# A change to a kernel

A Trainium2 kernel in raw Bass. Each change is traced through the code before it is run; then its result is given, and at the end why.

## The inputs

From the reference program:

~~~python
D_MODEL = 1024
BATCH = 1
SEQ = 256
DEPTH = 2
DEC_BATCH = 8
DEC_SEQ = 16
PAST_LEN = 256
CHUNK = 64
N_HEADS = 16
HEAD_DIM = D_MODEL // N_HEADS
D_FF = 2816
CONV_K = 31
N_A = DEPTH // 2
N_B = DEPTH - N_A
N_SUB = 3
ALPHA = float((2 * DEPTH) ** 0.25)
BETA = float((8 * DEPTH) ** -0.25)
Q_BLOCK = 128
LN_EPS = 1e-5
kernel_name = 'yoco_conformer_fox_stream_step'
_drawn_inputs = setup_inputs
def setup_inputs(seed: int = 0) -> dict:
    key = jax.random.key(seed)
    ks = jax.random.split(key, 40)
    n = lambda i, shape, s: jax.random.normal(ks[i], shape, jnp.float32) * s
    D = D_MODEL
    return {
        'x_prompt': n(0, (BATCH, SEQ, D), 1.0),
        'x_sample': n(1, (DEC_BATCH, DEC_SEQ, D), 1.0),
        'cache_conv': n(2, (N_A, DEC_BATCH, CONV_K - 1, D), 0.5),
        'cache_k': n(3, (DEC_BATCH, PAST_LEN, N_HEADS, HEAD_DIM), 1.0),
        'cache_v': n(4, (DEC_BATCH, PAST_LEN, N_HEADS, HEAD_DIM), BETA),
        'cache_logf': jax.nn.log_sigmoid(3.0 + n(5, (DEC_BATCH, PAST_LEN, N_HEADS), 1.0)),
        'c_prompt': n(6, (BATCH, D), 1.0),
        'c_sample': n(7, (DEC_BATCH, D), 1.0),
        'w_ada': n(8, (DEPTH, D, N_SUB * 3 * D), 0.1 * D ** -0.5),
        'b_ada': n(9, (DEPTH, N_SUB * 3 * D), 0.01),
        'ln_g': 1.0 + n(10, (DEPTH, N_SUB, D), 0.01),
        'ln_b': n(11, (DEPTH, N_SUB, D), 0.01),
        'ffn_w_gate': n(12, (DEPTH, 2, D, D_FF), D ** -0.5),
        'ffn_w_up': n(13, (DEPTH, 2, D, D_FF), D ** -0.5),
        'ffn_w_down': n(14, (DEPTH, 2, D_FF, D), BETA * D_FF ** -0.5),
        'pw1_w': n(15, (N_A, D, 2 * D), D ** -0.5),
        'pw1_b': n(16, (N_A, 2 * D), 0.01),
        'dw_w': n(17, (N_A, CONV_K, D), CONV_K ** -0.5),
        'dw_b': n(18, (N_A, D), 0.01),
        'conv_ln_g': 1.0 + n(19, (N_A, D), 0.01),
        'conv_ln_b': n(20, (N_A, D), 0.01),
        'pw2_w': n(21, (N_A, D, D), BETA * D ** -0.5),
        'pw2_b': n(22, (N_A, D), 0.01),
        'w_ada_kv': n(23, (D, 2 * D), 0.1 * D ** -0.5),
        'b_ada_kv': n(24, (2 * D,), 0.01),
        'w_k': n(25, (D, D), D ** -0.5),
        'w_v': n(26, (D, D), BETA * D ** -0.5),
        'w_f': n(27, (D, N_HEADS), D ** -0.5),
        'b_f': jnp.linspace(1.0, 6.0, N_HEADS, dtype=jnp.float32) + n(28, (N_HEADS,), 0.01),
        'w_q': n(29, (N_B, D, D), D ** -0.5),
        'w_o': n(30, (N_B, D, D), BETA * D ** -0.5),
    }
def setup_inputs(seed=0):
    import zlib
    import numpy as np
    out = dict(_drawn_inputs(seed))
    spreads = {}
    factors = {'cache_logf': 8.0,
     'b_ada': 3.721,
     'pw1_b': 5.351,
     'dw_b': 8.0,
     'conv_ln_g': 8.0,
     'conv_ln_b': 8.0,
     'pw2_b': 7.823,
     'b_ada_kv': 3.964}
    for name, (base, spread) in spreads.items():
        noise = np.random.default_rng([zlib.crc32(name.encode()), seed]).standard_normal(out[name].shape)
        drawn = base * np.exp(spread * noise) if base else spread * noise
        out[name] = __import__('jax').numpy.asarray(drawn.astype(out[name].dtype))
    for name, factor in factors.items():
        out[name] = (out[name] * factor).astype(out[name].dtype)
    return out
~~~

## The kernel

This version passes the check below. Parts that the changes do not touch are left out, as marked.

~~~python
from contextlib import ExitStack
import numpy as np
import concourse.bass as bass
from concourse import mybir
F32 = mybir.dt.float32
F32R = mybir.dt.float32r
ALU = mybir.AluOpType
ACT = mybir.ActivationFunctionType
AX = mybir.AxisListType
P = 128
D = 1024
KT = D // P
# ... lines 13 to 29 left out
RING = 4
DOWN_K = ((0, 8), (8, 7), (15, 7))
FFN_UNITS = 2 * FT + 3 * KT
# ... lines 33 to 38 left out
U_K = U_FFN1 + FFN_UNITS
U_V = U_K + KT
U_FFN2 = U_V + KT
# ... lines 42 to 82 left out
def build_program(nc, W, ADA0, ADA, par_d, con_d, x_d, c_d, conv_d, cw_d, kt_d, v_d, lf_d, wf_d,
                  y_o, kT_o, v_o, lf_o, conv_o, ncp_d, ncs_d):
    with ExitStack() as ctx:
# ... lines 86 to 232 left out
        FFN_M = [M_S0, M_S2, M_S3, M_S5]
        FFN_U = [U_FFN0, U_FFN1, U_FFN2, U_FFN3]
        FFN_LN = [0, 3, 4, 6]
        FFN_SUB = [0, 2, 3, 5]
        FFN_ADA = [(0, 5, 1), (15, 5, 2), (25, 3, 0), (36, 0, 0)]
        FFN_GAP = [(6, 7, 8), (22, 23, 24), (28, 29, 30), ()]
        B_CONV, B_CONV_GAP, B_PW2_GAP, B_ATT, B_O_GAP = 9, (10, 11), (12, 13, 14), 31, (34, 35)
        JP, JS = 16, 16
        def streams(ap):
            return ap.rearrange("p k (b t) -> p k b t", b=DB)
        def job(kind, i, j):
            return 4 * i + j + (JP if kind == "s" else 0)
        def earlier(kind, i, j):
            if j >= 0:
                return kind, i, j
            if isinstance(i, int) and i == 0:
                return None if kind == "p" else ("p", JP // 4 - 1, j + 4)
            return kind, i - 1, j + 4
        def width(kind, j):
            return P * (1 + j % 2) if kind == "p" else NK
        def window(ap, q):
            return (ap[:, q:q + SEQ],
                    ap[:, HIST + SEQ:UROW].rearrange("p (b t) -> p b t", b=DB)[:, :, q:q + DS])
        def over_tokens(ap, k):
            return ap.unsqueeze(3).to_broadcast([P, k, DB, DS])
        def piece_tile(place):
            return piece_at[place[:-1]][:, int(place[-1])]
        def eaten(q):
            return 2 + q + 1
        def last_in(places, s):
            return eaten(max(4 * b + kq for b in s for kq in range(4) if PLACES[b][kq][0] in places))
        def shifted_rows(queue, d, t):
            for g in range(4):
                queue.dma_start(u4[32 * t:32 * t + 32, d % 3, g, 0:UR], uF[32 * g:32 * g + 32, d, t:t + UR])\
                    .then_inc(u4_in[d % 3], 16)
        block = ctx.enter_context(nc.Block())
        @block.sync
        def _(sp):
            def w_unit(n, slot, wait=True):
                if wait:
                    sp.wait_ge(w_lo, n - (RING - 1))
                sp.dma_start(raw[:, slot, :], W[n]).then_inc(w_in[slot], 16)
            def w_units(n, count, wait=True):
                for j in range(count):
                    w_unit(n + j, j % RING, wait)
            def piece(s, kq):
                place, before = PLACES[s][kq], PIECE_USES[4 * s + kq][1]
                if before is not None and place[:3] == "raw":
                    sp.wait_ge(a_mm, eaten(before))
                sp.dma_start(piece_tile(place), ADA[4 * s + kq]).then_inc(piece_in[place], 16)
            def loop_piece(s, kq):
                sp.wait_ge(a_mm, 4 * s + kq + 1)
                sp.dma_start(araw[:, kq % 2], ADA[4 * s + kq]).then_inc(piece_in[RAW4[kq]], 16)
            def ffn(fi):
# ... lines 287 to 300 stand in the diff
                    return
                gap = FFN_GAP[fi]
                for m in range(24):
                    t, late = divmod(m - 3, 3)
                    if late == 0 and 0 <= t < 2 * n_down:
                        piece(s + n_up + t // 2, 2 * (t % 2))
                        piece(s + n_up + t // 2, 2 * (t % 2) + 1)
                    elif late == 0 and t == 2 * n_down:
                        piece(gap[0], 0)
                        piece(gap[0], 1)
                    if m == 9:
                        sp.wait_ge(w_used, u + 44)
                    if 10 <= m < 12:
                        piece(gap[0], m - 8)
                    elif 12 <= m < 16:
                        piece(gap[1], m - 12)
                    w_unit(u + 48 + m, m % RING)
                sp.wait_ge(w_used, u + FFN_UNITS)
                for kq in range(4):
                    piece(gap[2], kq)
            sp.dma_start(craw[:], c_d).then_inc(c_in, 16)
            sp.dma_start(par[:], par_d).then_inc(par_in, 16)
            sp.dma_start(con[:], con_d).then_inc(con_in, 16)
            for p, c in enumerate(FIRST):
                for j in range(2):
                    sp.dma_start(land[:, c, j], ADA0[2 * c + j]).then_inc(land_in[c], 16)
                if p == 1:
                    sp.dma_start(z[:], x_d).then_inc(x_in, 16)
                    w_units(U_FFN0, RING, wait=False)
            ffn(0)
            sp.dma_start(wf[:], wf_d).then_inc(wf_in, 16)
            sp.wait_ge(mean_ok, 1)
            sp.dma_start(conv_in[:], conv_d).then_inc(convc_in, 16)
            def load_taps(d):
                sp.dma_start(taps4[:, d % 2], cw_d[d].rearrange("p (q c) -> p q c", q=QUADS))\
                    .then_inc(taps_in[d % 2], 16)
            def conv_tile(d):
                sp.wait_ge(u_done, 2 + d + 1)
                if d > 2:
                    sp.wait_ge(cv_mm, d - 2)
                for t in range(2):
                    shifted_rows(sp, d, t)
                if d > 1:
                    sp.wait_ge(cv_mm, d - 1)
                    load_taps(d)
            load_taps(0)
            load_taps(1)
            piece(B_CONV, 0)
            piece(B_CONV, 1)
            for i in range(4):
                w_units(U_PW1 + RING + RING * i, RING)
                for d in (2 * i - 1, 2 * i):
                    if d >= 0:
                        conv_tile(d)
                if i == 2:
                    piece(B_CONV, 2)
                    piece(B_CONV, 3)
                elif i == 3:
                    piece(B_CONV_GAP[0], 0)
                    piece(B_CONV_GAP[0], 1)
            w_units(U_PW2 + RING, RING)
            conv_tile(KT - 1)
            sp.wait_ge(w_used, U_PW2)
            for s, kq in ((0, 2), (0, 3), (1, 0), (1, 1), (1, 2), (1, 3)):
                piece(B_CONV_GAP[s], kq)
            sp.wait_ge(convst_ok, 1)
            sp.dma_start(conv_o, conv_st[:]).then_inc(conv_out, 16)
            for kq in range(4):
                piece(B_PW2_GAP[0], kq)
            for kq in range(4):
                piece(B_PW2_GAP[1], kq)
            sp.wait_ge(conv_out, 16)
            for kq in range(4):
                piece(B_PW2_GAP[2], kq)
            ffn(1)
            sp.wait_ge(a_mm, last_in("H", FFN_GAP[1]))
            sp.dma_start(lfS[:, :, 0:PAST], lf_d).then_inc(lf_in, 16)
            w_units(U_K + RING, RING)
            sp.wait_ge(ncum_done, NG)
            sp.dma_start(ncs_d, lfS[:]).then_inc(nc_out, 16)
            sp.dma_start(ncp_d, lfP[:]).then_inc(nc_out, 16)
            sp.dma_start(lf_o, lf_n[:]).then_inc(nc_out, 16)
            w_units(U_V, 3 * RING)
            sp.wait_ge(kf_done, KT)
            sp.dma_start(kT_o, kF[:]).then_inc(kv_out, 16)
            sp.wait_ge(vs_done, 6)
# ... lines 387 to 392 stand in the diff
            sp.wait_ge(xa_done, 5 * KT)
            def prompt_k(pr, s):
                sp.dma_start(KP[:, s], kT_o[:, pr, 0:SEQ]).then_inc(kp_in[s], 16)
                sp.dma_start(ncP[:, s], ncp_d[bass.ds(2 * pr, 2), :].rearrange("(a h) s -> a h s", a=1))\
                    .then_inc(kp_in[s], 16)
            def prompt_v(pr, s):
                sp.dma_start(VP[:, s], v_o[0:SEQ, bass.ds(P * pr, P)].rearrange("(t p) n -> p t n", p=P))\
                    .then_inc(vp_in[s], 16)
            def stream_k(b, s):
                sp.dma_start(KTb[:, s], kt_d[b]).then_inc(sk_in[s], 16)
                sp.dma_start(ncS[:, s], ncs_d[:, b, :]).then_inc(sk_in[s], 16)
            def stream_v(b, s):
                sp.dma_start(Vb[:, s], v_d[b].rearrange("(t p) n -> p t n", p=P)).then_inc(sv_in[s], 16)
                sp.dma_start(Vn[:, s], v_o[bass.ds(SEQ + DS * b, DS), :]).then_inc(sv_in[s], 16)
            def next_k(b, s):
                sp.wait_ge(s_mm, JP + 2 * b - 2)
                stream_k(b, s)
            def next_v(b, s):
                sp.wait_ge(pv_mm, JP + 2 * b - 2)
                stream_v(b, s)
            for s in range(2):
                prompt_k(s, s)
                prompt_v(s, s)
            sp.dma_start(Kn[:], kT_o[:, :, SEQ:T]).then_inc(kn_in, 16)
            w_units(U_O, RING)
            stream_k(0, 0)
            stream_k(1, 1)
# ... lines 420 to 427 stand in the diff
                piece(B_ATT + i, 2)
                piece(B_ATT + i, 3)
                if i > 0:
                    sp.wait_ge(pv_mm, 4 * i)
                    prompt_v(2 * i + 1, 1)
                sp.wait_ge(s_mm, 4 * i + 4)
                prompt_k(2 * i + 3, 1)
                if i < 2:
                    piece(B_ATT + i + 1, 0)
                    piece(B_ATT + i + 1, 1)
                sp.wait_ge(pv_mm, 4 * i + 2)
                prompt_v(2 * i + 2, 0)
            sp.wait_ge(pv_mm, 12)
            prompt_v(7, 1)
            next_k(2, 0)
            next_k(3, 1)
            next_v(2, 0)
            with sp.Fori(1, 3) as i:
                next_k(2 * i + 2, 0)
                next_v(2 * i + 1, 1)
                next_k(2 * i + 3, 1)
                next_v(2 * i + 2, 0)
            next_v(7, 1)
            w_units(U_O + RING, RING)
            piece(B_O_GAP[0], 0)
            piece(B_O_GAP[0], 1)
            sp.wait_ge(o_done, JP + JS)
            for s, kq in ((0, 2), (0, 3), (1, 0), (1, 1), (1, 2), (1, 3)):
                piece(B_O_GAP[s], kq)
            ffn(3)
            for g in range(4):
                sp.wait_ge(y_done, g + 1)
                sp.dma_start(y_o[:, 2 * g:2 * g + 2], z[:, 2 * g:2 * g + 2]).then_inc(fin_out, 16)
            sp.wait_ge(fin_out, 64)
            sp.wait_ge(conv_out, 16)
        @block.gpsimd
        def _(pool):
            g = nc.gpsimd
            g.memset(qbd[:], 0.0).then_inc(init_pool, 1)
            def center(n, q):
                pool.wait_ge(cs_done, n + 1)
                if q == 2:
                    pool.wait_ge(xa_done, KT * (n + (n == 0)))
                if q == 0:
                    g.tensor_tensor(z[:, 0, :], z[:, 0, :], cS[:], ALU.subtract).then_inc(y0_done, 1)
                else:
                    ks = slice(2 * q, 2 * q + 2)
                    g.tensor_tensor(xa[:, ks, :], xa[:, ks, :], cS[:].unsqueeze(1).to_broadcast([P, 2, T]),
                                    ALU.subtract).then_inc(xcp_done, 1)
            def add_tile(n, k):
                pool.wait_ge(z_ready, 2 + KT * n + k + 1)
                if k == 2:
                    g.tensor_tensor(zs[:], z[:, 1, :], z[:, 2, :], ALU.add).then_inc(ys_done, 1)
                elif k > 2:
                    pool.wait_ge(ys_done, 5 * n + k - 2)
                    g.tensor_tensor(zs[:], zs[:], z[:, k, :], ALU.add).then_inc(ys_done, 1)
            def add_square(n, k):
                pool.wait_ge(sq_done, KT * n + k + 1)
                if k == 1:
                    g.tensor_tensor(sqs[:], sqb[:, 0], sqb[:, 1], ALU.add).then_inc(sqs_done, 1)
                else:
                    pool.wait_ge(sqs_done, 6 * n + k - 1)
                    g.tensor_tensor(sqs[:], sqs[:], sqb[:, k % 2], ALU.add).then_inc(sqs_done, 1)
            def sums(n):
                for q in (0, 2, 3):
                    center(n, q)
                for k in range(1, KT - 1):
                    add_tile(n, k)
                    add_square(n, k)
            def modulate(mi):
                n, _, _, kv = MODS[mi]
                dst = kv32 if mi in (3, 4) else h32
                if mi > 0:
                    pool.wait_ge(ab_done, mi)
                for k0, nk in PARTS:
                    ks = slice(k0, k0 + nk)
                    if mi == 0:
                        pool.wait_ge(ab0_done, k0 // 2 + 1)
                    if n >= 0:
                        pool.wait_ge(zn_done, KT * n + k0 + nk)
                    else:
                        pool.wait_ge(x_in, 16)
                    dd = streams(dst[:, ks, SEQ:T])
                    g.tensor_tensor(dd, streams(z[:, ks, SEQ:T]),
                                    over_tokens(Am[:, mi % 2, ks, 1:NG], nk), ALU.mult).then_inc(hs1_done, nk)
                    pool.wait_ge(hs1_done, KT * mi + k0 + nk)
                    g.tensor_tensor(dd, dd, over_tokens(Bm[:, mi % 2, ks, 1:NG], nk), ALU.add)\
                        .then_inc(hs_done, nk)
            def residual(e):
                for k in range(KT):
                    c = e * KT + k
                    g.tensor_scalar(xa[:, k, :], z[:, k, :], gA[:, c:c + 1], bA[:, c:c + 1],
                                    ALU.mult, ALU.add).then_inc(xa_done, 1)
            modulate(0)
# ... lines 522 to 527 stand in the diff
            for k in range(KT):
# ... lines 529 to 535 stand in the diff
                add_tile(1, k)
                add_square(1, k)
            for k in range(KT):
                g.tensor_copy(conv_st[:, k, 0:HIST], uF[:, k, SEQ:SEQ + HIST])
                op = g.tensor_copy(conv_st[:, k, HIST:].rearrange("p (b t) -> p b t", b=DB),
                                   uF[:, k, HIST + SEQ:UROW].rearrange("p (b t) -> p b t", b=DB)[:, :, DS:DS + HIST])
            op.then_inc(convst_ok, 1)
            sums(2)
            modulate(2)
            residual(2)
            sums(3)
            modulate(3)
            pool.wait_ge(f_mm, 1)
            pool.wait_ge(hl_done, 8 * M_KV + 8)
            modulate(4)
            residual(3)
            sums(4)
            modulate(5)
            residual(4)
            def pair_q(pr, s):
                for hh in range(2):
                    rows = slice(HD * hh, HD * hh + HD)
                    g.tensor_copy(qP[rows, s, hh, :], q32[rows, pr, 0:SEQ]).then_inc(qp_done, 1)
                    pool.wait_ge(qp_done, 2 * pr + hh + 1)
            def block_q(b, s):
                g.tensor_copy(knS[:, s], Kn[:, :, bass.ds(DS * b, DS)]).then_inc(qbd_done, 1)
                pool.wait_ge(qbd_done, 3 * b + 1)
                for hh in range(2):
                    rows = slice(HD * hh, HD * hh + HD)
                    g.tensor_copy(qbd[rows, s, :, DS * hh:DS * hh + DS], q32[rows, :, bass.ds(SEQ + DS * b, DS)])\
                        .then_inc(qbd_done, 1)
                    pool.wait_ge(qbd_done, 3 * b + hh + 2)
            g.memset(qP[:], 0.0).then_inc(init_pool, 1)
            pool.wait_ge(init_pool, 2)
            for s in range(2):
                pool.wait_ge(q_done, s + 1)
                pair_q(s, s)
            pool.wait_ge(q_done, KT)
            pool.wait_ge(kn_in, 16)
            for s in range(2):
                block_q(s, s)
            with pool.Fori(0, 3) as i:
                for s in range(2):
                    pool.wait_ge(s_mm, 4 * i + 2 * s + 2)
                    pair_q(2 * i + 2 + s, s)
            with pool.Fori(0, 3) as i:
                for s in range(2):
                    pool.wait_ge(s_mm, JP + 4 * i + 2 * s + 2)
                    block_q(2 * i + 2 + s, s)
            sums(5)
            modulate(6)
            residual(5)
            sums(6)
        @block.scalar
        def _(act):
            a = nc.scalar
            def refill(n, slot, wait_used=True):
                if wait_used:
                    act.wait_ge(w_used, n - (RING - 1))
                act.wait_ge(w_in[slot], landed(n, slot))
                a.activation(wH[:, slot, :], raw[:, slot, :], ACT.Copy).then_inc(w_hi, 1)
# ... lines 597 to 618 left out
            def split_h(m, mi, src, dst):
# ... lines 620 to 623 left out
                for k0, nk in PARTS:
# ... lines 625 to 638 left out
                    if mi == 0 and k0 == 1:
                        for n in range(RING):
                            refill(n, n, wait_used=False)
            def ffn(fi):
                u = FFN_U[fi]
                def gate_up(i):
                    for j in range(2):
# ... lines 646 to 649 left out
                        refill(n + RING, 2 * j)
                        refill(n + RING + 1, 2 * j + 1)
# ... lines 652 to 654 left out
                with act.Fori(0, 11) as i:
                    gate_up(i)
                a.preload_act_table(ACT.Sqrt)
                for dd in range(KT):
                    for j in range(3):
                        m = 3 * dd + j
                        if fi < 3 or m < 20:
                            refill(u + 48 + m, m % RING)
# ... lines 663 to 678 left out
            for d in range(KT):
# ... lines 680 to 686 left out
                refill(n + RING, 2 * j)
                refill(n + RING + 1, 2 * j + 1)
# ... lines 689 to 708 left out
            def projected(u, n_ln):
                for d in range(KT):
                    refill(u + RING + d, d % RING)
# ... lines 712 to 723 left out
            for i in range(2):
# ... lines 725 to 729 left out
                for j in range(RING):
                    n = U_K + RING * i + j
                    act.wait_ge(w_used, n + 1)
                    a.activation(kF[:, RING * i + j, :], bank[j][:, 0:T], ACT.Copy).then_inc(kf_done, 1)
                    refill(n + RING, j)
            act.wait_ge(nc_out, 48)
            split_h(M_S3, 4, kv32, hH)
            for half in range(2):
                for j in range(RING):
                    n = U_V + RING * half + j
                    refill(n + RING, j)
                for t in range(3):
                    a.activation(vS[:, t, half * 512:(half + 1) * 512], bank[3 * half + t][:, :], ACT.Copy)\
# ... lines 743 to 747 left out
            with act.Fori(0, 2) as i:
                for j in range(RING):
# ... lines 750 to 753 left out
                    refill(n + RING, j)
# ... lines 755 to 778 left out
            with act.Fori(1, 4) as i:
                body("p", i)
            body("s", 0)
            with act.Fori(1, 4) as i:
# ... lines 783 to 786 left out
            projected(U_O, 5)
            split_h(M_S5, 6, h32, hH)
            ffn(3)
            for k in range(KT):
                c = 6 * KT + k
                act.wait_ge(zn_done, KT * 6 + max(k + 1, 2 * (k // 2) + 2 if k > 1 else 0))
                op = a.activation(z[:, k, :], z[:, k, :], ACT.Identity, bias=pcol("ln_b", c), scale=pcol("ln_g", c))
                if k % 2:
                    op.then_inc(y_done, 1)
        @block.vector
        def _(dve):
            v = nc.vector
            small = [0]
            def step(op):
                small[0] += 1
                op.then_inc(sm_done, 1)
                dve.wait_ge(sm_done, small[0])
            def refill(n, slot):
                dve.wait_ge(w_hi, n + 1)
                v.tensor_tensor(wL[:, slot, :], raw[:, slot, :], wH[:, slot, :].bitcast(F32), ALU.subtract)\
                    .then_inc(w_lo, 1)
            def modulation(s, bank=ADB):
                dve.wait_ge(a_mm, 4 * s + 6)
                dve.wait_ge(a_mod, s + 1)
                v.transpose(adaT[:].rearrange("p m c -> p (m c)"), bank[:, 0:P]).then_inc(a_tv, 1)
                dve.wait_ge(a_tv, s + 2)
                k = 2 * FIRST_CHUNKS + 4 * s
                v.tensor_tensor(mods[:, bass.ds(k, 4), :], adaT[:, :, 0:NG],
                                pcol("b_ada", k, 4).unsqueeze(2).to_broadcast([P, 4, NG]), ALU.add).then_inc(a_mod, 1)
            def first_modulation(p):
                dve.wait_ge(a0_mm, p + 1)
                if p > 0:
                    dve.wait_ge(a0_mod, p)
                v.transpose(adaT[:, 0:2].rearrange("p m c -> p (m c)"), (ADB, MEAN)[p % 2][:, 0:64])\
                    .then_inc(a0_tv, 1)
                dve.wait_ge(a0_tv, p + 1)
                k = 2 * FIRST[p]
                v.tensor_tensor(mods[:, k:k + 2, :], adaT[:, 0:2, 0:NG],
                                pcol("b_ada", k, 2).unsqueeze(2).to_broadcast([P, 2, NG]), ALU.add).then_inc(a0_mod, 1)
            def center(n, k0, nk):
                dve.wait_ge(cs_done, n + 1)
                v.tensor_tensor(xa[:, k0:k0 + nk, :], xa[:, k0:k0 + nk, :],
                                cS[:].unsqueeze(1).to_broadcast([P, nk, T]), ALU.subtract).then_inc(xc_done, 1)
            def normalise(n, h=None, gap=(), second=bank[5]):
                def mean_out(k0, nk):
                    ks = slice(k0, k0 + nk)
                    v.tensor_tensor(z[:, ks, :], z[:, ks, :],
                                    mS[:].unsqueeze(1).to_broadcast([P, nk, T]), ALU.subtract)\
                        .then_inc(zc_done, nk)
                def scaled(k0, nk):
                    ks = slice(k0, k0 + nk)
                    dve.wait_ge(zc_done, KT * n + k0 + nk)
                    v.tensor_tensor(z[:, ks, :], z[:, ks, :],
# ... lines 840 to 855 stand in the diff
                        dve.wait_ge(a_mm, last_in("HL", gap) if any(PLACES[s][1][0] in "HL" for s in gap) else 2)
                    rest(*h, 0, 1)
                    rest(*h, 1, 1)
                if gap:
                    modulation(gap[0])
                    modulation(gap[1], second)
                mean_out(4, 2)
                scaled(4, 2)
                if h:
                    rest(*h, 2, 2)
                mean_out(6, 2)
                if h:
                    rest(*h, 4, 2)
                scaled(6, 2)
                if h:
                    rest(*h, 6, 2)
                for s in gap[2:]:
                    modulation(s)
            def prepare_first(pair):
                first_modulation(2 * pair)
                first_modulation(2 * pair + 1)
                dve.wait_ge(a0_mod, 2 * pair + 2)
                ks = slice(2 * pair, 2 * pair + 2)
                shift, scale = mods[:, 2 * pair:2 * pair + 2, :], mods[:, KT + 2 * pair:KT + 2 * pair + 2, :]
                gg = pcol("ln_g", 2 * pair, 2).unsqueeze(2).to_broadcast([P, 2, NG])
                bb = pcol("ln_b", 2 * pair, 2).unsqueeze(2).to_broadcast([P, 2, NG])
                step(v.scalar_tensor_tensor(Am[:, 0, ks], scale, 1.0, gg, ALU.add, ALU.mult))
                step(v.scalar_tensor_tensor(Bm[:, 0, ks], scale, 1.0, bb, ALU.add, ALU.mult))
                v.tensor_tensor(Bm[:, 0, ks], Bm[:, 0, ks], shift, ALU.add).then_inc(ab0_done, 1)
            def prepare(mi):
                _, e, vec, _ = MODS[mi]
                dve.wait_ge(a_mod, 1 + 2 * (vec + 2) - FIRST_CHUNKS // 2)
                shift, scale = mods[:, KT * vec:KT * vec + KT, :], mods[:, KT * vec + KT:KT * vec + 2 * KT, :]
                gg = pcol("ln_g", e * KT, KT).unsqueeze(2).to_broadcast([P, KT, NG])
                bb = pcol("ln_b", e * KT, KT).unsqueeze(2).to_broadcast([P, KT, NG])
                step(v.scalar_tensor_tensor(Am[:, mi % 2], scale, 1.0, gg, ALU.add, ALU.mult))
                step(v.scalar_tensor_tensor(Bm[:, mi % 2], scale, 1.0, bb, ALU.add, ALU.mult))
                v.tensor_tensor(Bm[:, mi % 2], Bm[:, mi % 2], shift, ALU.add).then_inc(ab_done, 1)
            def modulate(mi):
                dve.wait_ge(ab_done, mi)
                for k in range(KT):
                    v.tensor_scalar(kv32[:, k, 0:SEQ], z[:, k, 0:SEQ], Am[:, mi % 2, k, 0:1],
                                    Bm[:, mi % 2, k, 0:1], ALU.mult, ALU.add).then_inc(hp_done, 1)
            def rest(m, src, hi, lo, k0, nk):
                ks = slice(k0, k0 + nk)
                dve.wait_ge(hh_done, KT * m + k0 + nk)
                v.tensor_tensor(lo[:, ks, :], src[:, ks, :], hi[:, ks, :].bitcast(F32), ALU.subtract)\
                    .then_inc(hl_done, nk)
            def rest_h(m, src, hi, lo):
                for k0, nk in PARTS:
                    rest(m, src, hi, lo, k0, nk)
            def gate(r):
                vec = GATE_VEC[r]
# ... lines 909 to 935 left out
            def ffn(fi):
                u, (s, n_up, n_down) = FFN_U[fi], FFN_ADA[fi]
                r, n_ln = FFN_SUB[fi], FFN_LN[fi]
                def gate_up(i):
                    for j in range(2):
# ... lines 941 to 945 left out
                        refill(n + RING, 2 * j)
                        refill(n + RING + 1, 2 * j + 1)
# ... lines 948 to 951 left out
                if n_up:
                    with dve.Fori(0, n_up) as i:
# ... lines 954 to 956 left out
                if n_up < 5:
                    with dve.Fori(2 * n_up + 1, 11) as i:
# ... lines 959 to 961 left out
                for dd in range(KT):
                    for j in range(2):
                        m = 3 * dd + j
                        if fi < 3 or m < 20:
                            refill(u + 48 + m, m % RING)
# ... lines 967 to 969 left out
                    if dd in (2, 4) and dd // 2 <= n_down:
                        modulation(s + n_up + dd // 2 - 1)
# ... lines 972 to 977 left out
                    if fi < 3 or m < 20:
                        refill(u + 48 + m, m % RING)
# ... lines 980 to 995 left out
            for pair in range(KT // 2):
# ... lines 997 to 1000 left out
                if pair == 0:
                    for n in range(RING):
                        refill(n, n)
            ffn(0)
            dve.wait_ge(hist_ok, 3)
            def conv_out_tile(d):
                dve.wait_ge(cv_mm, d + 1)
                dve.wait_ge(xa_done, KT + d + 1)
                acc, b = bank[4 + d % 2][:, 0:T], pcol("dw_b", d)
                if d == 0:
                    v.tensor_scalar(z[:, d, :], acc, b, None, ALU.add).then_inc(z_ready, 1)
                else:
                    dve.wait_ge(cs_done, 2)
                    v.scalar_tensor_tensor(z[:, d, :], acc, b, cS[:], ALU.add, ALU.subtract).then_inc(z_ready, 1)
            for d in range(KT):
                j, n = d % 2, U_PW1 + 2 * d
                dve.wait_ge(sig_done, d + 1)
                A = bank[2 * j]
                uP, uS = window(uF[:, d], HIST)
                v.scalar_tensor_tensor(uP, A[:, 0:SEQ], pcol("pw1_b", d), sg[:, j, 0:SEQ], ALU.add, ALU.mult)
                v.scalar_tensor_tensor(uS, A[:, SEQ:T].rearrange("p (b t) -> p b t", b=DB),
                                       pcol("pw1_b", d), sg[:, j, SEQ:T].rearrange("p (b t) -> p b t", b=DB),
                                       ALU.add, ALU.mult).then_inc(u_done, 1)
                refill(n + RING, 2 * j)
                refill(n + RING + 1, 2 * j + 1)
                if d > 1:
                    conv_out_tile(d - 2)
            conv_out_tile(KT - 2)
            modulation(B_CONV)
            conv_out_tile(KT - 1)
            normalise(1, (M_PW2, h32, hH, hL), B_CONV_GAP, bank[3])
            def projected(u, r, n_ln, with_bias, gap):
                gate(r)
                dve.wait_ge(xa_done, KT * (r + 1))
                for d in range(KT):
                    if d == 1:
                        center(n_ln, 1, 1)
                    if d == KT - 1:
                        for mi in PREP[r]:
                            prepare(mi)
                    dve.wait_ge(w_used, u + d + 1)
                    add_residual(r, d, bank[d % RING], d % 2, bias=pcol("pw2_b", d) if with_bias else None)
                    refill(u + RING + d, d % RING)
                    if d == 1:
                        center(n_ln, 2, 2)
                normalise(n_ln, NEXT_H[r], gap)
            projected(U_PW2, 1, 2, True, B_PW2_GAP)
            ffn(1)
            for n in range(U_K + RING, U_K + 2 * RING):
                refill(n, n % RING)
            dve.wait_ge(f_mm, 1)
            step(v.tensor_scalar(lf_l[:], bank[6][0:H, 0:T], par[0:H, PAR["b_f"][0]:PAR["b_f"][0] + 1], None,
                                 ALU.add))
            step(v.tensor_scalar(lf_m[:], lf_l[:], 0.0, None, ALU.min))
# ... lines 1055 to 1060 stand in the diff
            for b in range(DB):
                v.tensor_tensor_scan(lfS[:, b, :], one_row.to_broadcast([H, NK]), lfS[:, b, :], 0.0,
                                     ALU.mult, ALU.subtract).then_inc(ncum_done, 1)
# ... lines 1064 to 1071 stand in the diff
            ffn(2)
            for n in range(U_Q + RING, U_O + RING):
                refill(n, n % RING)
            def row_max(kind, i, j):
                slot, w = j % 4, width(kind, j)
                dve.wait_ge(s_mm, job(kind, i, j) + 1)
                if kind == "p":
                    v.tensor_reduce(nmx[:, slot, :], bank[slot][:, 0:2 * w].rearrange("p (h w) -> p h w", h=2),
                                    AX.X, ALU.max, negate=True).then_inc(nm_done, 1)
                else:
                    v.tensor_reduce(nmx[:, slot, 0:1], bank[slot][:, 0:w], AX.X, ALU.max, negate=True)\
                        .then_inc(nm_done, 1)
            def norm(kind, i, j):
                J, slot, w = job(kind, i, j), j % 4, width(kind, j)
                n = 2 if kind == "p" else 1
                dve.wait_ge(p_done, J + 1)
                v.reciprocal(rin[:, slot, 0:n], rsm[:, slot, 0:n]).then_inc(ri_done, 1)
                dve.wait_ge(ri_done, J + 1)
                if kind == "p":
                    pr = prS[:, slot, 0:2 * w].rearrange("p (h w) -> p h w", h=2)
                    v.tensor_tensor(pr, pr, rin[:, slot, :].unsqueeze(2).to_broadcast([P, 2, w]), ALU.mult)\
                        .then_inc(pn_done, 1)
                else:
                    v.tensor_scalar(prS[:, slot, 0:w], prS[:, slot, 0:w], rin[:, slot, 0:1], None, ALU.mult)\
                        .then_inc(pn_done, 1)
            def out_prompt(i, j):
                dve.wait_ge(pv_mm, job("p", i, j) + 1)
                v.tensor_copy(z[:, 2 * i + j // 2, P * (j % 2):P * (j % 2) + P], bank[6][:, 0:P]).then_inc(o_done, 1)
            def out_token(i, j):
                dve.wait_ge(pv_mm, job("s", i, j) + 1)
                v.tensor_copy(om[:, j % 2, :], bank[6][:, 0:P]).then_inc(om_done, 1)
            def out_stream(i, j):
                dve.wait_ge(o_mm, 4 * i + j + 1)
                for hh in range(2):
                    rows = slice(HD * hh, HD * hh + HD)
                    src = bank[4 + (j + 1) % 2][rows, 384:512].rearrange("p (k c) -> p k c", k=4)
                    op = v.tensor_copy(z[rows, 4 * (j % 2):4 * (j % 2) + 4, bass.ds(SEQ + DS * (2 * i + j // 2), DS)],
                                       src[:, :, DS * hh:DS * hh + DS])
                op.then_inc(o_done, 1)
            def body(kind, i, scores=True):
                for j in range(4):
                    if kind == "p" and j == 1 and (not isinstance(i, int) or i > 0):
                        modulation(B_ATT - 1 + i)
                    if scores:
                        row_max(kind, i, j)
                    jn, jv, jo = (earlier(kind, i, j - n) for n in (1, 3, 4))
                    if jn and (scores or j < 1):
                        norm(*jn)
                    if jv and (scores or j < 3):
                        (out_prompt if jv[0] == "p" else out_token)(*jv[1:])
                    if jo and jo[0] == "s":
                        out_stream(*jo[1:])
            dve.wait_ge(xa_done, 5 * KT)
            body("p", 0)
            with dve.Fori(1, 4) as i:
                body("p", i)
            body("s", 0)
            with dve.Fori(1, 4) as i:
# ... lines 1130 to 1135 left out
        def _(pe):
# ... lines 1137 to 1183 left out
            def loop_piece(s, s0, kq):
                if kq == 0:
                    pe.wait_ge(a_tv, s + 1)
                pe.wait_ge(piece_in[RAW4[kq]], 32 * (s - s0) + 16 * PIECE_USES[4 * s0 + kq][0] + 16)
                ada_piece(kq, araw[:, kq % 2])
# ... lines 1189 to 1208 left out
            def ffn(fi):
                u, (s, n_up, n_down) = FFN_U[fi], FFN_ADA[fi]
                m = FFN_M[fi]
                def gate_up(i, block=None, half=0):
                    for j in range(2):
# ... lines 1214 to 1217 left out
                        if block is not None:
                            loop_piece(block, s, 2 * half + j)
                lead(u, hH, hL, m, {0: first_two_pairs, 2: lambda: first_pair(2),
                                    4: lambda: first_pair(3)} if fi == 0 else {})
                if n_up:
                    with pe.Fori(0, n_up) as i:
                        gate_up(2 * i + 1, s + i, 0)
                        gate_up(2 * i + 2, s + i, 1)
                if n_up < 5:
                    with pe.Fori(2 * n_up + 1, 11) as i:
                        gate_up(i)
                for dd in range(KT):
                    pe.wait_ge(z_ready, KT * FFN_LN[fi] + dd + 1)
                    for j, (k0, nk) in enumerate(DOWN_K):
# ... lines 1232 to 1235 left out
                        if j > 0 and dd < 2 * n_down:
                            body_piece(s + n_up + dd // 2, 2 * (dd % 2) + j - 1)
# ... lines 1238 to 1298 left out
            lead(U_K, kvH, kvL, M_KV)
# ... lines 1300 to 1303 left out
            for j in range(RING):
                pe.wait_ge(kf_done, j + 1)
                unit(U_K + RING + j, j, bank[j][:, 0:T], kvH, kvL)
            for half in range(2):
                if half == 0:
                    pe.wait_ge(kf_done, KT)
                for j in range(RING):
                    n = U_V + RING * half + j
                    pe.wait_ge(w_lo, n + 1)
                    for t in range(3):
                        tok = slice(P * t, P * t + P)
                        for kk in range(2):
                            k = 2 * j + kk
                            for q, (h, w) in enumerate(((kvH, wH), (kvH, wL), (kvL, wH))):
                                op = mm(bank[3 * half + t][:, :], h[:, k, tok],
# ... lines 1319 to 1402 left out
            def body(kind, i, block=None, new=True):
                for j in range(4):
# ... lines 1405 to 1413 left out
                    if block is not None:
                        loop_piece(block, B_ATT, j)
            body("p", 0, B_ATT)
            with pe.Fori(1, 3) as i:
                body("p", i, B_ATT + i)
            body("p", 3)
            body("s", 0)
            with pe.Fori(1, 4) as i:
# ... lines 1422 to 1430 left out
def _weight_stream(i):
# ... lines 1432 to 1446 left out
    square(U_K, i["w_k"])
    W[U_V:U_V + KT] = i["w_v"].reshape(4, 2, P, 2, 512).transpose(3, 0, 2, 1, 4).reshape(KT, P, UNIT)
# ... lines 1449 to 1526 left out
~~~

## The check

Each version is built for the chip and then run in the instruction-level simulator with its race detector on. The run must end, and the outputs must be finite and agree with the reference within bounds. A version can fail by a data race, a semaphore race, a deadlock, NaN or inf, wrong values, a read of memory that it has not written, or a refusal by the build. The simulator fills memory that was never written with NaN and refuses most reads of bytes that still belong to an earlier tile.

## Change 1, to the kernel above

~~~diff
--- before.py
+++ after.py
@@ -287,14 +287,17 @@
                 u, (s, n_up, n_down) = FFN_U[fi], FFN_ADA[fi]
                 if fi not in (0, 2):
                     w_units(u, RING)
+                w_units(u + RING, RING)
                 if n_up:
                     with sp.Fori(0, n_up) as i:
                         for half in range(2):
-                            loop_piece(s + i, 2 * half)
-                            loop_piece(s + i, 2 * half + 1)
-                            w_units(u + RING + 8 * i + 4 * half, RING)
-                with sp.Fori(2 * n_up, 11) as i:
-                    w_units(u + RING + RING * i, RING)
+                            for j in range(2):
+                                for k in (2 * j, 2 * j + 1):
+                                    w_unit(u + 2 * RING + 8 * i + 4 * half + k, k)
+                                loop_piece(s + i, 2 * half + j)
+                if n_up < 5:
+                    with sp.Fori(2 * n_up, 10) as i:
+                        w_units(u + 2 * RING + RING * i, RING)
                 if fi == 3:
                     with sp.Fori(0, 5) as i:
                         w_units(u + 48 + RING * i, RING)
@@ -387,6 +390,8 @@
             sp.dma_start(v_o.rearrange("(t p) n -> p t n", p=P), vS[:]).then_inc(kv_out, 16)
             ffn(2)
             w_units(U_Q + RING, RING)
+            piece(B_ATT, 0)
+            piece(B_ATT, 1)
             sp.wait_ge(kv_out, 32)
             sp.wait_ge(nc_out, 48)
             sp.wait_ge(hl_done, 8 * M_S4 + 8)
@@ -420,8 +425,6 @@
             sp.wait_ge(q_done, KT)
             stream_v(0, 0)
             stream_v(1, 1)
-            piece(B_ATT, 0)
-            piece(B_ATT, 1)
             for i in range(3):
                 sp.wait_ge(s_mm, 4 * i + 2)
                 prompt_k(2 * i + 2, 0)
@@ -522,6 +525,7 @@
             pool.wait_ge(init_dve, 1)
             residual(0)
             sums(0)
+            modulate(1)
             pool.wait_ge(convc_in, 16)
             g.memset(uF[:, :, 0:HIST], 0.0).then_inc(hist_ok, 1)
             g.memset(uF[:, :, UROW:UW], 0.0).then_inc(hist_ok, 1)
@@ -529,7 +533,6 @@
                 op = g.tensor_copy(uF[:, k, HIST + SEQ:UROW].rearrange("p (b t) -> p b t", b=DB)[:, :, 0:HIST],
                                    conv_in[:, k])
             op.then_inc(hist_ok, 1)
-            modulate(1)
             residual(1)
             center(1, 0)
             for k in range(1, KT - 1):
@@ -840,16 +843,16 @@
                                     rstd[:].unsqueeze(1).to_broadcast([P, nk, T]), ALU.mult).then_inc(zn_done, nk)
                 dve.wait_ge(ms_done, n + 1)
                 mean_out(0, 1)
-                mean_out(1, 1)
                 dve.wait_ge(var_ok, n + 1)
                 dve.wait_ge(msq_done, n + 1)
                 v.tensor_tensor(rstd[:], VAR[:, 0:T], msq[:], ALU.subtract).then_inc(vr_done, 1)
-                mean_out(2, 2)
+                mean_out(1, 1)
                 dve.wait_ge(sd_done, n + 1)
                 v.reciprocal(rstd[:], rstd[:]).then_inc(rs_done, 1)
                 dve.wait_ge(rs_done, n + 1)
                 scaled(0, 1)
                 scaled(1, 1)
+                mean_out(2, 2)
                 scaled(2, 2)
                 if h:
                     if gap:
@@ -1055,6 +1058,8 @@
             v.scalar_tensor_tensor(lf_e[:], lf_m[:], -2.0, lf_l[:], ALU.mult, ALU.add).then_inc(lf_chain, 1)
             dve.wait_ge(lfg_done, 1)
             step(v.tensor_tensor(lf_n[:], lf_m[:], lf_g[:], ALU.subtract))
+            for n in range(U_V, U_V + RING):
+                refill(n, n % RING)
             dve.wait_ge(lf_in, 16)
             step(v.tensor_copy(lfS[:, :, PAST:NK], lf_n[:, SEQ:T].rearrange("h (b t) -> h b t", b=DB)))
             one_row = pcol("ln_g", 0)[0:H, :]
@@ -1064,8 +1069,6 @@
             v.tensor_tensor_scan(lfP[:], one_row.to_broadcast([H, SEQ]), lf_n[:, 0:SEQ], 0.0,
                                  ALU.mult, ALU.subtract).then_inc(ncum_done, 1)
             modulate(4)
-            for n in range(U_V, U_V + RING):
-                refill(n, n % RING)
             rest_h(M_S3, kv32, hH, hL)
             for n in range(U_V + RING, U_FFN2 + RING):
                 refill(n, n % RING)
~~~

### Trace

**Step 1. The hunks.**
- SP `ffn`: units `u+4..u+7` go out first, then pairs of units alternate with one `loop_piece`. Touches `raw`, `araw`, `w_in`, `piece_in`, and waits on `w_lo` and `a_mm`.
- SP: `piece(B_ATT, 0)` and `piece(B_ATT, 1)` move (with the next hunk) from after `stream_v(1, 1)` to before the `kv_out` wait.
- Pool: `modulate(1)` moves ahead of the `convc_in` wait, the `uF` memsets and the history copies. Touches `h32`, `hs1_done`, `hs_done`, `hist_ok`.
- DVE `normalise`: `mean_out(1,1)` moves behind the `rstd` subtraction, and `mean_out(2,2)` behind `scaled(1,1)`. Touches `z`, `rstd`, `zc_done`, `zn_done`.
- DVE: the refills of `U_V..U_V+3` move (with the last hunk) from after `modulate(4)` to before `dve.wait_ge(lf_in, 16)` and the scans. Touches `wL`, `w_hi`, `w_lo`, `ncum_done`.

**Step 2. Does the SP loop still load every unit once?** FFN units 4..47 are due.
- n_up=5: the prefix gives u+4..u+7. i=0 gives u+8..u+15, i=2 gives u+24..u+31, i=4 gives u+40..u+47. The second loop is skipped.
- n_up=3: the first loop ends at u+8+16+4+3 = u+31. `Fori(2 * n_up, 10)` runs 6..9 and gives u+32..u+47.
- n_up=0: the loop 0..9 gives u+8..u+47.

The offset before k is a multiple of four from u, so slot k is the same slot as before. Coverage is exact.

**Step 3. Can the new unit/piece order lock?** Take i=0. Units u+8 and u+9 wait for `w_lo` up to u+6, that is, unit u+5 has been split. DVE does that refill in gate 0, j=0 (`refill(n + RING, 2 * j)` and the line after it), after PE has used u and u+1. Neither needs piece (s,0), which PE takes in gate 1 after units u+4 and u+5.

Piece q waits `a_mm >= 4*s+kq+1`. With `eaten(q)` = q+3, that is piece q-2 eaten, from the loop's third piece on the last tenant of `araw[:, kq % 2]`. In a middle trip, i=2, half 1, j=1: units u+30 and u+31 need u+27 split, which belongs to gate 5. Piece (s+2,3) needs piece (s+2,1), eaten in gate 5, and PE takes it in gate 6. At i=4, half 1, j=1, units u+46 and u+47 need u+43 split in gate 9, and the piece is eaten in gate 10. Each load depends on earlier gates only. DVE's lines 954 to 956 are not printed, but the second loop's start at 2*n_up+1 fits gates 2i+1 and 2i+2 being done there. No cycle shows.

**Step 4. Are the early B_ATT pieces safe?** `piece` waits `a_mm >= eaten(before)` for a raw place that had a tenant. The tenant is at most block 30, whose pieces SP issued inside `ffn(2)`. Units U_Q..U_Q+7 are already issued too: `ffn(2)` reaches u+71, which is U_Q+3, and `w_units(U_Q + RING, RING)` does the rest. PE can therefore eat the earlier pieces without anything SP issues later. The allocation of `araw` is left out, so aliasing cannot be checked; the printed lines show none.

**Step 5. Pool `modulate(1)` first.** It waits `ab_done >= 1` and `zn_done` up to 8. Does DVE need the history before that? `dve.wait_ge(hist_ok, 3)` stands after `ffn(0)`, and normalisation 0 precedes it, so `zn_done` rises without `hist_ok`. The memsets and copies follow, and DVE still waits for all three counts before writing `uF`.

Could `uF` overlap `h32`? The old order wrote the zeros and history first and `h32` second, and that history had to survive, so those bytes are separate. `conv_in` is allocated in unseen lines; nothing printed places it in `h32`. Inside `modulate`, the `hs1_done` wait covers the Pool read-after-write hazard between its two instructions.

**Step 6. `normalise`.** The new `zc_done` sequence is 1 (tile 0), 2 (tile 1), 4 (tiles 2,3), 6, 8. `scaled(0,1)` needs 1, `scaled(1,1)` needs 2, and `scaled(2,2)` needs 4, with `mean_out(2,2)` issued immediately before it. The wait `dve.wait_ge(zc_done, KT * n + k0 + nk)` closes the same-engine read-after-write. `rstd` is still written after `var_ok` and `msq_done`, inverted after `sd_done`, and read after `rs_done`. `zn_done` keeps its order 1, 2, 4. This hunk leaves the arithmetic alone.

**Step 7. The moved DVE refills: who supplies their data?** New DVE order: `lf_n` step, then `refill(U_V .. U_V+3)`, then `dve.wait_ge(lf_in, 16)`, the `lfS` copy, eight stream scans and one `lfP` scan.

`refill(n)` begins with `dve.wait_ge(w_hi, n + 1)`, so the first asks for `w_hi >= U_V+1`. ACT increments `w_hi` for unit U_V in its K loop: with i=1, j=0, n = U_K+4, it runs `refill(n + RING, j)` on U_K+8 = U_V. That refill waits `act.wait_ge(w_in[slot], landed(n, slot))`, so unit U_V must have landed in `raw`.

**Step 8. When does SP load U_V?** `ffn(1)` ends at u+48+23 = u+71. FFN_UNITS = 44+24 = 68, so that is U_K+3. Next, `w_units(U_K + RING, RING)` loads U_K+4..U_K+7 = U_V-1. Then SP runs, in this order:
- `sp.wait_ge(ncum_done, NG)`
- the three `nc_out` DMAs
- `w_units(U_V, 3 * RING)`

No other printed load touches U_V before that wait. It is printed and unchanged.

**Step 9. Who raises `ncum_done`?** The printed increments are the scans: one per b in `range(DB)` (8) plus the `lfP` scan, 9 in all, which fits NG being the eight streams plus the prompt. They stand after the moved refills on DVE's in-order queue.

The cycle is:
- DVE at `refill(U_V)` waits for `w_hi`.
- ACT waits for `w_in[0]` of unit U_V.
- SP has not issued that DMA, because it waits for `ncum_done >= NG`.
- DVE raises `ncum_done` only past the refill.

**Step 10. Can anything break it?** In the old order the refills followed both the scans and `modulate(4)`, so SP had been released by then. An `lf_in` landing does not help, since DVE has not reached that wait. Timing cannot help either: `ncum_done` is zero until the first scan, and this is its first use. Any positive threshold blocks SP.

**Step 11. Weighing.** The SP interleave, early pieces, Pool move and `normalise` reorder all close on printed waits, apart from the unseen allocations. The moved U_V refills form a three-engine cycle, DVE to ACT to SP and back, on every schedule, met at the K/V phase. Any alias race would only be possible, while this cycle is certain. The forecast is that the run stalls after the forget-gate steps with DVE waiting on `w_hi`.

Verdict before the run: it deadlocks (chance of passing: 2 in 100).

### Result

The version deadlocked.

~~~text
DeadlockException: Deadlock detected!
simulate(): machine quiescent with 20 timeline(s) still parked — deadlock:
  core 0 I-1642: parked on SemWait { wait: SyncWait { sync_type: semaphore, id: 152, ant_name: Some("cs_done"), wait_mode: sem_ge_imm, wait_value: Some(5), wait_reg: None }, receive_overhead_ns: 35 }
  core 0 I-2791: parked on SemWait { wait: SyncWait { sync_type: semaphore, id: 116, ant_name: Some("w_in0"), wait_mode: sem_ge_imm, wait_value: Some(688), wait_reg: None }, receive_overhead_ns: 8 }
  core 0 I-4643: parked on SemWait { wait: SyncWait { sync_type: semaphore, id: 120, ant_name: Some("w_hi"), wait_mode: sem_ge_imm, wait_value: Some(169), wait_reg: None }, receive_overhead_ns: 7 }
[cut]
~~~

## Trying a fix

Step 9 found this cycle. `w_hi` at 169 is DVE's `refill(U_V)`, with `U_V` = 168; `w_in0` at 688 = 16 * 43 is ACT waiting for that unit. Pool's `cs_done` at 5 is downstream. The refills must follow the nine scans, yet can still precede `modulate(4)`.

~~~diff
--- before.py
+++ after.py
@@ -1059,6 +1059,4 @@
             dve.wait_ge(lfg_done, 1)
             step(v.tensor_tensor(lf_n[:], lf_m[:], lf_g[:], ALU.subtract))
-            for n in range(U_V, U_V + RING):
-                refill(n, n % RING)
             dve.wait_ge(lf_in, 16)
             step(v.tensor_copy(lfS[:, :, PAST:NK], lf_n[:, SEQ:T].rearrange("h (b t) -> h b t", b=DB)))
@@ -1069,4 +1067,6 @@
             v.tensor_tensor_scan(lfP[:], one_row.to_broadcast([H, SEQ]), lf_n[:, 0:SEQ], 0.0,
                                  ALU.mult, ALU.subtract).then_inc(ncum_done, 1)
+            for n in range(U_V, U_V + RING):
+                refill(n, n % RING)
             modulate(4)
             rest_h(M_S3, kv32, hH, hL)
~~~

The scans now raise `ncum_done` to NG before DVE asks for U_V, so SP can load it. ACT refills it in its K loop, before the split that needs `modulate(4)`, so the new place adds no printed cycle. The slots keep their `w_used` and `w_lo` waits. What remains is a fault hidden behind the stall: the three-block loop of `ffn(2)` or the early B_ATT pieces, which rest partly on left-out lines. Passing is likelier than not. Chance of passing: 85 in 100.

The patched version passed the check.

The run confirms the cure: the scans now release SP before DVE asks for U_V. The patch gives up placing these refills ahead of the scans, but keeps them ahead of `modulate(4)`. "The refills must follow the nine scans" holds only while SP's order stays; loading U_V before SP's `ncum_done` wait is another place to mend. Calling `cs_done` downstream guesses at left-out lines. The patched version was not run on a chip.

## Why change 1 failed

The deciding rule comes from the code: each engine's stream meets its waits in order, so work that raises a semaphore cannot stand behind a wait for data whose load first waits for a count that only this work can complete. Before the change the scans stood ahead of the refills, so the same SP order closed no cycle. The Trainium skill's page Debugging Trainium Hangs lists unsatisfiable semaphore waits as a cause, so a chip would be expected to hang too; this was not run.

The trace in hindsight. The forecast was right, and steps 7 to 9 decided it. The patched version keeps the SP interleave, early pieces, Pool move and `normalise` order, so the check accepts them together; that settles nothing for a chip. Step 3 leaned on left-out DVE lines, and steps 4 and 5 left the allocations of `araw` and `conv_in` open, as the trace said.

To carry over. When a wait for loaded data moves ahead of work on one engine, check whether the queue that issues the load first waits for a semaphore that this same work raises, following the chain through any engine in between.
